# A change to a kernel

A Trainium2 kernel in raw Bass. Each change is traced through the code before it is run; then its result is given, and at the end why.

## The inputs

From the reference program:

~~~python
D_MODEL = 1024
BATCH = 1
SEQ = 256
DEPTH = 1
CHUNK = 64
Q_BLOCK = 128
ATT_HEADS = 8
ATT_HEAD_DIM = 64
ATT_WIDTH = ATT_HEADS * ATT_HEAD_DIM
IDX_HEADS = 8
IDX_DIM = 64
TOPK_MAX = 256
REL_BUCKETS = 32
REL_MAX_DIST = 1024
CONV_CH = 512
CONV_WIDTH = 31
N_BRANCH = 2
PEER_HEADS = 8
N_KEYS = 128
N_EXPERTS = N_KEYS * N_KEYS
PEER_QDIM = 256
PEER_HALF = PEER_QDIM // 2
PEER_TOPK = 16
PEER_TOKEN_BLOCK = 128
PLE_DIM = 256
EPS = 1e-6
IN_WIDTHS = (ATT_WIDTH, ATT_WIDTH, ATT_WIDTH, IDX_HEADS * IDX_DIM, IDX_DIM, IDX_HEADS, 2 * CONV_CH, N_BRANCH * D_MODEL)
IN_TOTAL = 3 * ATT_WIDTH + IDX_HEADS * IDX_DIM + IDX_DIM + IDX_HEADS + 2 * CONV_CH + N_BRANCH * D_MODEL
CTX_LEN = 256
GRID_W = 64
D_MIX = D_MODEL
D_CONV = D_MIX // 2
D_RWKV = D_MIX - D_CONV
RWKV_HEAD = 64
RWKV_HEADS = D_RWKV // RWKV_HEAD
W_LORA = 64
A_LORA = 64
G_LORA = 128
N_DIR = 2
D_FF = ((8 * D_MODEL // 3 + 127) // 128) * 128
PROJ = 3 * D_CONV + 3 * D_RWKV + W_LORA + A_LORA + G_LORA
def setup_inputs(seed=0):
    out = dict(first_inputs(seed))
    for name, value in second_inputs(seed + 1).items():
        if name != "x":
            out[name + "_2"] = value
    return out
def setup_inputs(seed=0):
    import zlib
    import numpy as np
    out = dict(_drawn_inputs(seed))
    spreads = {}
    factors = {'rel_bias': 3.026,
     'b_gate': 5.868,
     'q_norm_g': 3.935,
     'k_norm_g': 4.287,
     'conv_ln_b': 3.869,
     'ple_norm_g': 6.212,
     'ctx_2': 8.0,
     'c_ctx_2': 8.0,
     'ada_b_2': 4.541,
     'rw_w0_2': 3.631,
     'rw_w_up_2': 8.0,
     'rw_a0_2': 2.868,
     'rw_k_k_2': 24.172,
     'rw_k_a_2': 8.0,
     'rw_ln_g_2': 5.931,
     'rw_ln_b_2': 64.0,
     'ffn_conv_b_2': 40.77,
     'norm2_g_2': 3.113}
    for name, (base, spread) in spreads.items():
        noise = np.random.default_rng([zlib.crc32(name.encode()), seed]).standard_normal(out[name].shape)
        drawn = base * np.exp(spread * noise) if base else spread * noise
        out[name] = __import__('jax').numpy.asarray(drawn.astype(out[name].dtype))
    for name, factor in factors.items():
        out[name] = (out[name] * factor).astype(out[name].dtype)
    return out
~~~

## The kernel

This version passes the check below. Parts that the changes do not touch are left out, as marked.

~~~python
from contextlib import ExitStack
import math
import numpy as np
import concourse.bass as bass
from concourse import mybir
F32 = mybir.dt.float32
U32 = mybir.dt.uint32
ALU = mybir.AluOpType
ACT = mybir.ActivationFunctionType
AX_X = mybir.AxisListType.X
P = 128
T = 256
TB = T // P
D = 1024
# ... lines 15 to 43 left out
QUADS, QP = 4, 32
ADA_SLOTS = 4
WSLOTS = 2
# ... lines 47 to 53 left out
    at, out = 0, {}
# ... lines 55 to 61 left out
    at, out = 0, {}
# ... lines 63 to 70 left out
        at, w = cols[name]
# ... lines 72 to 108 left out
def weight_tiles(dram):
    order = []
    def tile(name, *parts, width=512):
        order.append((name, width, parts))
    def part(w, k0, kc, c0, n, at=0):
        return (w[k0 * P:(k0 + kc) * P, c0:c0 + n].rearrange("(k p) n -> p k n", p=P), kc, at, n)
    w = dram["w_in"]
# ... lines 116 to 119 left out
    tile("kiwi", part(w, 0, DC, KI0, 64), part(w, 0, DC, KI0, 72, 64), width=136)
    for i in range(4):
        tile(f"gate{i}", part(w, 0, DC, GATE0 + 512 * i, 512))
    for i in range(2):
        tile(f"conv_out{i}", part(dram["w_conv_out"], 0, CC, 512 * i, 512))
    for i in range(2):
        tile(f"att_out{i}", part(dram["w_att_out"], 0, CC, 512 * i, 512))
    for i in range(2):
        tile(f"mix_out{i}", part(dram["w_out"], 0, DC, 512 * i, 512))
    for i in range(4):
        tile(f"peer_q{i}", part(dram["w_peer_q"], 0, DC, 512 * i, 512))
    w = dram["w_in_2"]
    tile("ctx_k", part(w, 0, DC, K20, 512))
    tile("ctx_v", part(w, 0, DC, V20, 512))
    tile("ctx_lora", part(w, 0, DC, LORA0, 128), width=128)
    for i in range(2):
        tile(f"ple_proj{i}", part(dram["w_ple_proj"], 0, 2, 512 * i, 512))
    for i in range(2):
        tile(f"ple_gate{i}", part(dram["w_ple_gate"], 0, DC, 512 * i, 512))
    tile("x_k", part(w, 0, DC, K20, 512))
    tile("x_lora", part(w, 0, DC, LORA0, 256), width=256)
    for name, c in (("x_v", V20), ("x_r", R0), ("x_cc", CC0), ("x_cx", CX0), ("x_cb", CB0)):
        tile(name, part(w, 0, DC, c, 512))
    for i in range(2):
        tile(f"rw_out{i}", part(dram["w_out_2"], 0, DC, 512 * i, 512))
    for i in range(FC // 2):
        tile(f"up{i}", part(dram["ffn_w_up"], 0, DC, 256 * i, 256),
             part(dram["ffn_w_up"], 0, DC, DFF + 256 * i, 256, 256))
    for i in range(0, FC, 4):
        tile(f"down{i // 4}", part(dram["ffn_w_down"], i, min(4, FC - i), 0, 1024), width=1024)
    return order
def build(nc, dram, out_dram):
    SC, n_small = small_columns()
    KC, n_const = const_columns()
    tiles = weight_tiles(dram)
    tile_at = {name: i for i, (name, _, _) in enumerate(tiles)}
    with ExitStack() as ctx:
        sems = {}
        def S(name):
            if name not in sems:
                sems[name] = ctx.enter_context(nc.semaphore(name))
            return sems[name]
# ... lines 162 to 179 left out
        ring = sb("weights", [P, WSLOTS, 4096])
# ... lines 181 to 195 left out
        PS = whole(ctx.enter_context(nc.psum_tensor("psum", [P, 8, 512], F32)), [P, 8, 512])
        G = [PS[:, 2 * i:2 * i + 2, :].rearrange("p i n -> p (i n)") for i in range(2)]
# ... lines 198 to 247 left out
        dots, gelu, acts = [r.take(RING).rearrange("p (g n) -> p g n", n=GROUP) for _ in range(3)]
# ... lines 249 to 251 left out
        quad_ring = ring[:, tile_at["ple_proj0"] % WSLOTS, 1024:4096].rearrange("p (g n) -> p g n", g=QUADS - 1)
# ... lines 253 to 263 left out
        gbc = r.take(D)
        r = rest
        sc = [r.take(2 * PH * NK).rearrange("p (g n) -> p g n", g=2 * PH) for _ in range(TB)]
# ... lines 267 to 279 left out
        spread_e, spread_g = [r.take(HEADS * PK * QUADS) for _ in range(2)]
# ... lines 281 to 286 left out
        def scan_memory(full, r, free, beside=None):
# ... lines 288 to 311 left out
            if full:
                m.sG, m.sH = [r.take(512).rearrange("p (g q n) -> p g q n", g=2, q=RC) for _ in range(2)]
# ... lines 314 to 317 left out
                m.yT = tile()
            return m
        ctx_m = scan_memory(False, r, [a2[:, 0:1024], a2[:, 1024:2048]],
                            ring[:, tile_at["ctx_lora"] % WSLOTS, 1024:4096])
        ctx_end = r.at
        class Split(Region):
            def take(self, n, dt=F32):
                if self.at < after_rows < self.at + n:
                    self.at = hold
                return Region.take(self, n, dt)
        r = Split(0)
        gup = r.take(512)
        x_m = scan_memory(True, r, [r.take(1024), r.take(1024)])
        cb = r.take(1024).rearrange("p (c t) -> p c t", c=RC)
        ucc = r.take(RC * (T + 2)).rearrange("p (c t) -> p c t", c=RC)
        mixed2 = actT
        x_end = r.at
        r = Region(0)
        ffT = r.take(FC * T).rearrange("p (c t) -> p c t", c=FC)
        img = r.take(4 * (GR + 2) * (GW + 2)).rearrange("p (i y x) -> p i y x", i=4, y=GR + 2)
        facc = r.take(4 * T).rearrange("p (i t) -> p i t", i=4)
        fsil = r.take(4 * T).rearrange("p (i t) -> p i t", i=4)
        fgbc = r.take(D)
        assert r.at <= after_rows
        quad_last = Region(ctx_end).take(D)
        pT = normed[:, 0, 0:512].rearrange("p (k t) -> p k t", k=2)
        pproj = high
        sgate = Region(after_rows - 4096).take(2048).rearrange("p (b n) -> p b n", b=TB)
        ctx_m.tiles, ctx_m.wide, ctx_m.roots = ("ctx_k", "ctx_lora", "ctx_v"), G, G[0]
        x_m.tiles = ("x_k", "x_lora", "x_v")
        x_m.wide = [AUX[:, 2 * i:2 * i + 2, :].rearrange("p i n -> p (i n)") for i in range(2)]
        x_m.roots = x_m.wide[0]
        x_back = Scan()
        x_back.full, x_back.tiles, x_back.wide = x_m.full, x_m.tiles, x_m.wide
        x_back.sA, x_back.sAT, x_back.sX, x_back.sV, x_back.sB = x_m.sA, x_m.sAT, x_m.sX, x_m.sV, x_m.sB
        x_back.sG, x_back.sH = x_m.sG, x_m.sH
        x_back.k, x_back.kk, x_back.v, x_back.vtok, x_back.r = x_m.k, x_m.kk, x_m.v, x_m.vtok, x_m.r
        x_back.lora, x_back.pc, x_back.MT, x_back.N = x_m.lora, x_m.pc, x_m.MT, x_m.N
        x_back.Q, x_back.yT = x_m.Q, x_m.yT
        slot = [ring[:, tile_at[name] % WSLOTS, :].rearrange("p (i n) -> p i n", i=4) for name in ("x_cx", "x_cb")]
        tile_of = lambda a: a.rearrange("p (c t) -> p c t", c=RC)
        x_back.L, x_back.b, x_back.kd, x_back.x = [tile_of(slot[0][:, i, :]) for i in range(4)]
        x_back.y, x_back.cum, x_back.alpha, x_back.e = [tile_of(slot[1][:, i, :]) for i in range(4)]
        x_back.kappa = x_back.e
        x_back.beta, x_back.rho = cb, tile_of(ucc.rearrange("p c t -> p (c t)")[:, 0:1024])
        x_back.atok, x_back.btok, x_back.ktok = [t.rearrange("p c t -> p (c t)").rearrange("p (j n) -> p j n", j=TB)
                                                 for t in (x_back.L, x_back.x, x_back.y)]
        x_m.apart, ctx_m.apart, x_back.apart = False, False, True
        ctok = Region(after_mod + 1024).take(TB * D).rearrange("p (b n) -> p b n", b=TB)
        cnormed = keysT.rearrange("p g n -> p (g n)").rearrange("p (b n) -> p b n", b=TB)
        assert ctx_m.lora.shape[-1] and after_mod + 3 * 1024 + T <= qpT_end
        def bc(ap, *shape):
# ... lines 370 to 380 stand in the diff
                    sv_ = Solve(sp, True)
                    for who in ("pe", "act", "dve"):
                        sv_.wait(who, 3, sv_.events[who][-1])
                if name == "ctx_lora":
                    sp_ctx(sp)
                if name == "ple_proj1":
                    sp_last_tokens(sp)
                if name == "ple_gate0":
# ... lines 389 to 408 stand in the diff
            for c in range(n_chunks):
                for k in range(kc):
                    mm = nc.tensor.matmul(out[:, c * T:(c + 1) * T], w[:, k, c * P:(c + 1) * P], act[:, k, :],
                                          start=(k == 0), stop=(k == kc - 1))
            mm.then_inc(S("tile_done"), 1)
        def pe_tokens(pe, name, act):
            w, out = pe_tile(pe, name)
            kc = w.shape[1]
            for b in range(TB):
                for k in range(kc):
                    mm = nc.tensor.matmul(out[:, b * 512:(b + 1) * 512], act[:, k, b * P:(b + 1) * P], w[:, k, :],
                                          start=(k == 0), stop=(k == kc - 1))
                if b == 0 and name in HALF_TILES:
                    mm.then_inc(S("half_done"), 1)
            mm.then_inc(S("tile_done"), 1)
        HALF_TILES = ("mix_out1", "ple_gate1", "rw_out1")
        def half_product(eng, name, b):
            if b:
                return product(eng, name)
            eng.wait_ge(S("half_done"), HALF_TILES.index(name) + 1)
            return G[tile_at[name] % 2]
        def product(eng, name, chunks=4):
            i = tile_at[name]
            eng.wait_ge(S("tile_done"), i + 1)
            return G[i % 2]
        def freed(name):
            return S(f"freed{tile_at[name] % 2}")
        def feat(ps, n=4):
            return ps[:, 0:n * T].rearrange("p (c t) -> p c t", c=n)
        def toks(ps):
            return ps[:, :].rearrange("p (b n) -> p b n", b=TB)
        ACT_LOADS = ("lora", "ctx", "pT", "gup", "fg")
        def act_load(act, name, dst, src):
            if ACT_LOADS.index(name):
                act.wait_ge(S("act_load"), 16 * ACT_LOADS.index(name))
            act.dma_start(dst, src).then_inc(S("act_load"), 16)
        def act_loaded(name):
            return 16 * (ACT_LOADS.index(name) + 1)
        NORM_ORDER = ("nc",)
        def so_far(tag, per_norm, n):
            return NORM_ORDER.index(tag) * per_norm + n
        def act_norm(act, tag, src, dst, col, ready=(), gain=False):
            for b in range(1):
                for name, v in ready:
                    act.wait_ge(S(name), v)
                nc.scalar.activation(dst[:, b, :], src[:, b, :], ACT.Square,
                                     accum_out=stat[:, col + b:col + b + 1]).then_inc(S("norm_squares"), 1)
            act.wait_ge(S("norm_squares"), so_far(tag, TB, TB))
            nc.scalar.activation(stat[:, col + 2:col + 4], stat[:, col:col + 2], ACT.Sqrt, scale=1.0 / D,
                                 bias=K("eps")).then_inc(S("norm_root"), 1)
            if not gain:
                act.wait_ge(S("norm_recip"), so_far(tag, 1, 1))
                nc.scalar.activation(dst[:, 0, :], src[:, 0, :], ACT.Copy,
                                     scale=stat[:, col + 4:col + 5]).then_inc(S("normed_ok"), 1)
        def dve_norm(dve, steps, tag, src, dst, col, gain=None, ready=()):
# ... lines 464 to 493 left out
        def copy_turned(eng, tag, banks, gain, shift, dst, odd, which=None):
# ... lines 495 to 586 left out
        def pe_norm_tile(pe, tag, name, tokens=False):
# ... lines 588 to 614 left out
            mm.then_inc(S("tile_done"), 1)
# ... lines 616 to 631 left out
        def pe_project(pe):
# ... lines 633 to 650 left out
            mm.then_inc(S("tile_done"), 1)
# ... lines 652 to 724 left out
        def act_first(act):
# ... lines 726 to 739 left out
            for g, name in enumerate(("q", "k")):
# ... lines 741 to 792 left out
        def dve_first(dve, st):
# ... lines 794 to 802 left out
            def some(n):
                for _ in range(n):
# ... lines 805 to 874 left out
                st.link(nc.vector.scalar_tensor_tensor(logit[:, :, 0:n], aux_slots(n), HD ** -0.5, bias8[:, :, 0:n],
                                                       ALU.mult, ALU.add))
                st.link(nc.vector.tensor_reduce(smax, logit[:, :, 0:n], AX_X, ALU.max))
                nc.vector.tensor_tensor(logit[:, :, 0:n], logit[:, :, 0:n], bc(smax, P, AH, n),
                                        ALU.subtract).then_inc(S("lg_sub"), 1)
                dve.wait_ge(S("lg_exp"), b + 1)
                st.link(nc.vector.tensor_reduce(ssum, logit[:, :, 0:n], AX_X, ALU.add))
                st.link(nc.vector.reciprocal(ssum, ssum))
                nc.vector.tensor_tensor(logit[:, :, 0:n], logit[:, :, 0:n], bc(ssum, P, AH, n),
                                        ALU.mult).then_inc(S("lg_n"), 1)
            some(7)
            st.settle()
            for i in range(2):
                if i:
                    some(3)
                dve.wait_ge(freed("gate2"), tile_at["gate2"] // 2 + 1)
                dve.wait_ge(freed("gate3"), tile_at["gate3"] // 2 + 1)
                nc.vector.tensor_tensor(mixT[:, 4 * i:4 * i + 4, :], feat(product(dve, f"conv_out{i}")),
                                        gates[:, DC + 4 * i:DC + 4 * i + 4, :], ALU.mult).then_inc(
                                            freed(f"conv_out{i}"), 1)
            for i in range(2):
                some(3)
                nc.vector.tensor_tensor(ysq, feat(product(dve, f"att_out{i}")), gates[:, 4 * i:4 * i + 4, :],
                                        ALU.mult).then_inc(freed(f"att_out{i}"), 1)
                dve.wait_ge(freed(f"att_out{i}"), tile_at[f"att_out{i}"] // 2 + 1)
                nc.vector.tensor_tensor(mixT[:, 4 * i:4 * i + 4, :], mixT[:, 4 * i:4 * i + 4, :], ysq,
                                        ALU.add).then_inc(S("mix_ok"), 2)
                dve.wait_ge(S("mix_ok"), 2 * i + 2)
            some(10)
            add_product(dve, "mix_out", "x1", lambda: some(8))
            return mod
        bias8 = biasm.rearrange("p (s t) -> p s t", s=AH)
        def add_product(dve, name, tag, between):
            dst = xres[:, :, 0:512]
            nc.vector.tensor_tensor(dst, toks(product(dve, f"{name}0")), dst, ALU.add).then_inc(freed(f"{name}0"), 1)
            between()
            for b in range(TB):
                dst = halves_of(xres, b, 1)
                nc.vector.tensor_tensor(dst, toks(half_product(dve, f"{name}1", b))[:, b, :], dst, ALU.add).then_inc(
                    freed(f"{name}1") if b else S("norm_dve"), 1)
        def wait_freed(eng, name):
            eng.wait_ge(freed(name), tile_at[name] // 2 + 1)
        CONST_HEAD = KC["flip"][0]
        def sp_start(sp):
            sp.dma_start(xres, dram["x"].rearrange("(b p) d -> p b d", p=P)).then_inc(S("x_in"), 16)
            sp.dma_start(const[:, 0:CONST_HEAD], dram["const"][:, 0:CONST_HEAD]).then_inc(S("const_in"), 16)
            sp.dma_start(small[:, :], dram["small"]).then_inc(S("small_in"), 16)
        def pool_first(pool):
            pool.dma_start(relb, dram["rel_bias"]).then_inc(S("rel_in"), 16)
            pool.dma_start(onehot, dram["onehot"]).then_inc(S("rel_in"), 16)
            pool.wait_ge(S("rel_cp"), 1)
            pool.dma_start(scratch, hbias).then_inc(S("rel_in"), 16)
            pool.wait_ge(S("rel_in"), 48)
# ... lines 928 to 934 stand in the diff
                if j >= ADA_SLOTS:
                    pool.wait_ge(S("ada_used"), j - ADA_SLOTS + 1)
                pool.dma_start(adaw[:, j % ADA_SLOTS, :], dram["ada_wT"][j * P:(j + 1) * P, :]).then_inc(
                    S(f"ada_in{j % ADA_SLOTS}"), 16)
        def dve_modulation(dve, st):
            dve.wait_ge(S("silu_c"), 1)
            for j in range(6 * DC):
                if j == 2 * DC:
                    dve.wait_ge(S("silu_c"), 2)
                slot = j % ADA_SLOTS
                dve.wait_ge(S(f"ada_in{slot}"), 16 * (j // ADA_SLOTS + 1))
                both = j < 2 * DC
                for n in range(2 if both else 1):
                    rest = (1.0, 0.0, ALU.mult, ALU.add, modT[:, j, n:n + 1])
                    w, c = adaw[:, slot, :], silu_c[:, n, :] if both else silu_0
                    if n == both:
                        nc.vector.tensor_tensor_reduce(w, w, c, *rest).then_inc(S("ada_used"), 1)
                    else:
                        product_ = mixT[:, 4 * (j % 2):4 * (j % 2) + 4, :].rearrange("p c t -> p (c t)")
                        st.settle(1)
                        st.run(nc.vector.tensor_tensor_reduce(product_, w, c, *rest))
                    yield
        normed_rows = nc.dram_tensor("normed_rows", (T, D), F32, kind="Internal").ap()
        scratch = nc.dram_tensor("bias_rows", (AH, 3 * P), F32, kind="Internal").ap()
        PER_TURN = RING // GROUP
        TURNS = NSEL // RING
        GROUPS = PER_TURN * TURNS
        SUMS = AUX[:, 0:2, :]
        SUM_READS = 3
        assert TURNS * RING == NSEL and RING % QUADS == 0 and GROUP * 2 == QUADS
        def rows_ahead(b, t, g):
            return t * RING + (NSEL * b + g * GROUP)
        def turn_slots(b, t, first=0, count=RING):
            for k in range(first, first + count):
                n = NSEL * b + k
                yield k, n % RING, t * RING + n, t + n // RING + 1
        SELECT_PIECES = 10
        SELECT_EVERY = 8
        def score_bank(quarter, b):
            return 2 + b
        SPREAD = {what: AUX[:, 2 + i, 0:HEADS * PK] for i, what in enumerate("eg")}
        FIRST = {what: AUX[:, i, 0:HEADS * PK] for i, what in enumerate("eg")}
        def pe_spread(pe, what, turn, dst):
            pe.wait_ge(S(f"spread_{what}_in"), turn + 1)
            if turn:
                pe.wait_ge(S("sc_cp"), QUARTERS * TB)
            if turn:
                pe.wait_ge(S("eidx_ok" if what == "e" else "gates_done"), turn)
            src = spread_e if what == "e" else spread_g
            n = HEADS * PK
            for j in range(QUADS):
                mm = nc.tensor.matmul(dst[QP * j:QP * (j + 1), :], K("ident_q"), src[:, n * j:n * (j + 1)],
                                      start=True, stop=True)
            mm.then_inc(S(f"spread_{what}"), 1)
        def pe_select(pe, b, quarter):
            for _ in range(SELECT_PIECES - 1):
                yield
            for what in "eg":
                pe_spread(pe, what, QUARTERS * b + quarter, SPREAD[what])
            yield
        def quad_row(b, g):
            if b == 0:
                return (normed, high)[g // 2][:, g % 2, :]
            return quad_ring[:, g, :] if g < QUADS - 1 else quad_last
        def sp_last_tokens(sp):
            sp.wait_ge(S("normed_out"), 16)
            sp.dma_start(quad_last, normed_rows[P:2 * P]).then_inc(S("last_tokens"), 16)
        def pe_quads(pe):
            pe.wait_ge(S("last_tokens"), 16)
            pe.wait_ge(S("ckk_dve"), 3)
            for g in range(QUADS):
                if g >= 2:
                    pe.wait_ge(S("quads_cp"), g - 1)
                for i in range(2):
                    for j in range(QUADS):
                        mm = nc.tensor.matmul(G[g % 2][QP * j:QP * (j + 1), 512 * i:512 * (i + 1)],
                                              K("ident")[:, QP * g:QP * (g + 1)], quad_last[:, 512 * i:512 * (i + 1)],
                                              start=True, stop=True)
                        if i == 1:
                            mm.then_inc(S("quads_pe"), 1)
                yield
        def act_quads(act):
            product(act, "ctx_v")
            for g in range(QUADS):
                act.wait_ge(S("quads_pe"), QUADS * (QUADS if g == QUADS - 1 else g + 1))
                nc.scalar.copy(quad_row(1, g), G[g % 2]).then_inc(S("quads_cp"), 1)
                yield
        def act_quad_tokens(act, half):
            for j in range(QUADS):
                src = normed_rows[0:P].rearrange("(g t) d -> t g d", g=QUADS)
                act.dma_start((normed, high)[half][QP * j:QP * (j + 1), :, :], src[:, 2 * half:2 * half + 2, :]).then_inc(
# ... lines 1026 to 1032 stand in the diff
                pe_scores(pe, i)
            pe_spread(pe, "e", 0, FIRST["e"])
            for c in pe_features_by_chunk(pe, f"peer_q{QUARTERS - 2}", actT):
                if c == 1:
                    pe_spread(pe, "g", 0, FIRST["g"])
        def pe_scores(pe, i):
            wait_freed(pe, f"peer_q{i}")
            for b in range(TB):
                if i:
                    pe.wait_ge(S("sc_cp"), TB * (i - 1) + b + 1)
                for g in range(4 * i, 4 * i + 4):
                    mm = nc.tensor.matmul(AUX[:, score_bank(i, b), (g % 4) * P:(g % 4 + 1) * P],
                                          qpT[:, g, b * P:(b + 1) * P], keysT[:, g, :], start=True, stop=True)
                mm.then_inc(S("sc_pe"), 1)
        def pe_features_by_chunk(pe, name, act):
            w, out = pe_tile(pe, name)
            for c in range(4):
                for k in range(DC):
                    mm = nc.tensor.matmul(out[:, c * T:(c + 1) * T], w[:, k, c * P:(c + 1) * P], act[:, k, :],
                                          start=(k == 0), stop=(k == DC - 1))
                if c == 3:
                    mm.then_inc(S("tile_done"), 1)
                yield c
        def pe_late_queries(pe):
            pe_scores(pe, QUARTERS - 2)
            for _ in pe_features_by_chunk(pe, f"peer_q{QUARTERS - 1}", actT):
                yield
            pe_scores(pe, QUARTERS - 1)
            yield
        def act_queries(act):
            act_function("n2", ACT.Sqrt)
            wait_freed(act, "mix_out0")
            for b in range(TB):
                act_squares(act, "n2", b, 0)
            act_first_half(act, "n2")
            act.wait_ge(S("norm_dve"), norm_at("dve", "n2", "add0"))
            act_squares(act, "n2", 0, 1)
            act_root(act, "n2", 0)
            act_root(act, "n2", 1)
            copy_chunks(act, "n2", lambda c: C("ffn_g", c), None, 0)
            act.wait_ge(S("norm_dve"), norm_at("dve", "n2", "row1"))
            act.dma_start(normed_rows.rearrange("(b p) d -> p b d", p=P), normed).then_inc(S("normed_out"), 16)
            for i in range(QUARTERS - 2):
                act_query(act, i)
                if i == 0:
                    act.wait_ge(S("ada_used"), 6 * DC)
                act_scores(act, i)
                if i == 0:
                    act.wait_ge(S("normed_out"), 16)
                    act.wait_ge(S("chunk_pe"), chunks_before("n2") + DC)
                    for half in range(2):
                        act_quad_tokens(act, half)
            for _ in act_select(act, 0, 0):
                pass
            nc.scalar.activation(stat[:, 60:61], K("eps"), ACT.Gelu_apprx_tanh)
            act_query(act, QUARTERS - 2)
        def act_query(act, i):
            nc.scalar.copy(qpT[:, 4 * i:4 * i + 4, :], feat(product(act, f"peer_q{i}"))).then_inc(freed(f"peer_q{i}"), 1)
        def act_scores(act, i):
            for b in range(TB):
                act.wait_ge(S("sc_pe"), TB * i + b + 1)
                nc.scalar.copy(sc[b][:, 4 * i:4 * i + 4, :],
                               AUX[:, score_bank(i, b), :].rearrange("p (g n) -> p g n", n=P)).then_inc(S("sc_cp"), 1)
        def act_late_queries(act):
            act_scores(act, QUARTERS - 2)
            yield
            for _ in range(2):
                yield
            act_query(act, QUARTERS - 1)
            yield
            act_scores(act, QUARTERS - 1)
            yield
        def act_select(act, b, quarter):
            for _ in range(5):
                yield
            act.wait_ge(S("gate_sub"), QUARTERS * b + quarter + 1)
            nc.scalar.activation(tsc, tsc, ACT.Exp).then_inc(S("gate_exp"), 1)
            yield
        def dve_queries(dve, st, mod):
            wait_freed(dve, "mix_out0")
            wait_freed(dve, "mix_out1")
# ... lines 1114 to 1120 stand in the diff
                                               ALU.mult, ALU.mult).then_inc(S("norm_dve"), 1)
            for _ in mod:
                pass
            dve.wait_ge(S("ada_used"), 6 * DC)
            st.settle()
            for part, n in ((slice(0, 2 * DC), 2), (slice(2 * DC, 6 * DC), 1)):
                dst = modT[:, part, 0:n]
                bias = C("ada_b", part.start, part.stop - part.start)
                st.run(nc.vector.tensor_tensor(dst, dst, bc(bias, P, part.stop - part.start, n), ALU.add))
            st.settle()
            for g, first, n, gain in NORMS.values():
                ins = nc.vector.scalar_tensor_tensor(scaleT[:, g, :], modT[:, first + DC:first + 2 * DC, n], 1.0,
                                                     C(gain, 0, DC), ALU.add, ALU.mult)
            ins.then_inc(S("mod_ok"), 1)
            st.run(nc.vector.tensor_scalar(onemka, C("k_a", 0, RC), -1.0, 1.0, ALU.mult, ALU.add))
            st.settle()
        def dve_select(dve, st, b, quarter):
            heads = range(quarter * PH // QUARTERS, (quarter + 1) * PH // QUARTERS)
            n_h = len(heads)
            n_s = 2 * n_h
            scores = sc[b][:, 2 * heads[0]:2 * heads[-1] + 2, :]
            turn = QUARTERS * b + quarter
            dve.wait_ge(S("sc_cp"), TB * quarter + b + 1)
            for g in range(n_s):
                st.run(nc.vector.max(out=sv[:, g, 0:8], in_=scores[:, g, :]))
            st.settle()
            for g in range(n_s):
                st.run(nc.vector.max_index(out=si[:, g, 0:8], in_max=sv[:, g, 0:8], in_values=scores[:, g, :]))
                st.run(nc.vector.match_replace(out=sc2[:, g, :], in_to_replace=sv[:, g, 0:8],
                                               in_values=scores[:, g, :], imm_value=TAKEN))
            st.settle()
            yield
            for g in range(n_s):
                st.run(nc.vector.max(out=sv[:, g, 8:16], in_=sc2[:, g, :]))
            st.settle()
            yield
            for g in range(n_s):
                st.run(nc.vector.max_index(out=si[:, g, 8:16], in_max=sv[:, g, 8:16], in_values=sc2[:, g, :]))
            st.settle()
            st.link(nc.vector.tensor_copy(sif, si))
            yield
            v = sv.rearrange("p (h s) k -> p h s k", s=2)
            ix = sif.rearrange("p (h s) k -> p h s k", s=2)
            at = 0
            for a in range(PK // 2):
                n = PK // (a + 1)
                st.run(nc.vector.tensor_tensor(cs[:, :, at:at + n], v[:, :, 0, a:a + 1].to_broadcast([P, n_h, n]),
                                               v[:, :, 1, 0:n], ALU.add))
                st.run(nc.vector.scalar_tensor_tensor(ci[:, :, at:at + n],
                                                      ix[:, :, 0, a:a + 1].to_broadcast([P, n_h, n]), float(NK),
                                                      ix[:, :, 1, 0:n], ALU.mult, ALU.add))
                at += n
# ... lines 1173 to 1229 left out
        def pool_rows(pool):
            for n in range(TB * NSEL):
# ... lines 1232 to 1239 left out
                nc.gpsimd.indirect_dma_start(
                    out=rows[:, n % RING, :], out_offset=None, in_=dram["experts"],
# ... lines 1242 to 1272 left out
        def pe_group(pe, b, t, g, count):
            pe.wait_ge(S("diag_ok"), rows_ahead(b, t, g) + count)
            for i in range(2):
                for k, pos, n, filled in turn_slots(b, t, g * GROUP, count):
                    first = isinstance(t, int) and t == 0 and k < QUADS
                    last = isinstance(t, int) and t == TURNS - 1 and k >= RING - QUADS
                    mm = nc.tensor.matmul(SUMS[sum_part(k, i), i, :], diag[:, pos, :], rows[:, pos, D + 512 * i:D + 512 * (i + 1)],
                                          start=first, stop=last, skip_group_check=True)
                    if i:
                        mm.then_inc(S("row_used"), 1)
        def groups_of_rows(eng, group, b, first, last):
            while first < last:
                t, g = divmod(first, PER_TURN)
                if g or t == 0 or last - first < 2 * PER_TURN:
                    group(eng, b, t, g, GROUP)
                    first += 1
                else:
# ... lines 1290 to 1295 left out
                    first = PER_TURN * end
        def pe_rows(pe, b, first, last):
            if first == 0:
# ... lines 1299 to 1303 left out
            groups_of_rows(pe, pe_group, b, first, last)
# ... lines 1305 to 1359 left out
        def act_ple_load(act):
            act.wait_ge(S("dots_ok"), GROUPS)
            act_load(act, "pT", pT, dram["pT"].rearrange("(k p) t -> p k t", p=P))
# ... lines 1363 to 1371 left out
        def pe_ple_proj(pe):
# ... lines 1373 to 1378 left out
            for g, first in enumerate((2 * DC, 5 * DC)):
                wait_freed(pe, f"ple_proj{g}")
                for c in range(DC):
                    mm = nc.tensor.matmul(gate_bank(g)[:, c * P:(c + 1) * P],
                                          modT[:, first + c, 0:1].to_broadcast([P, P]), K("ident"), start=True, stop=True)
                mm.then_inc(S("gatebc_pe"), 1)
                yield
        def gate_bank(g):
            return G[tile_at[f"ple_proj{g}"] % 2]
        NORMS = dict(x1=(0, 0, 0, "norm1_g"), ctx=(1, 0, 1, "norm1_g"), x2=(2, 3 * DC, 0, "norm2_g"))
        def sp_ctx(sp):
            wait_freed(sp, "mix_out1")
            act_load(sp, "lora", loraup, dram["lora_up"].rearrange("d p n -> p d n"))
            sp.wait_ge(S("sc_pe"), QUARTERS * TB)
            act_load(sp, "ctx", ctok, dram["ctx"].rearrange("(b p) d -> p b d", p=P))
# ... lines 1394 to 1397 left out
        def modulated(norm):
            g, first, n, _ = NORMS[norm]
            return (lambda c: scaleT[:, g, c:c + 1]), (lambda c: modT[:, first + c, n:n + 1])
        def pe_events(full):
            e = ["A", "AT", "B"] + (["G", "H"] if full else []) + ["BV", "ST0", "S0"]
# ... lines 1403 to 1405 left out
        def dve_events(full):
            return (["A", "AT", "B", "V0"] + (["G", "H"] if full else []) + [f"V{n}" for n in range(1, SOLVE_LEVELS)]
# ... lines 1408 to 1413 left out
        class Solve:
# ... lines 1415 to 1417 left out
            def sem(self, who):
                return S(f"{self.t}_{who}_solve")
# ... lines 1420 to 1432 left out
        def woven(pieces, steps, at):
            for k, _ in enumerate(pieces):
                if k in at:
                    next(steps)
        def pe_scan_common(pe, m, t):
            yield
            for name in m.tiles:
# ... lines 1440 to 1473 left out
        def dve_scan_common(dve, st, m, t):
            wait_freed(dve, m.tiles[0])
# ... lines 1476 to 1498 left out
        def pe_direction(pe, m, t, d):
# ... lines 1500 to 1520 left out
            for i, (src, buf) in enumerate(((m.alpha, 0), (m.b, 1), (m.kd, 0))):
# ... lines 1522 to 1530 left out
        def act_direction(act, m, t, d):
# ... lines 1532 to 1534 left out
            for h, (dst, bias) in enumerate(((m.L, "w0"), (m.b, "a0"))):
# ... lines 1536 to 1627 left out
        def pe_pair(pe, m, t, d, j):
# ... lines 1629 to 1636 left out
            def products(order, dst, at, left, right, n=64):
                for k, (g, c, q) in enumerate(order):
# ... lines 1639 to 1677 left out
            for k, (g, c, q) in enumerate(four):
# ... lines 1679 to 1687 left out
            if full:
                for k, (g, c, q) in enumerate(four):
# ... lines 1690 to 1693 left out
                for k, (g, c, q) in enumerate(four):
# ... lines 1695 to 1781 left out
        def pe_chain(pe, m, t):
# ... lines 1783 to 1785 left out
            for step in range(NCH):
                for d in range(2):
                    pe.wait_ge(S(t + "hist"), 2 * step + d if step else 1)
                    for q in range(RC):
                        for g in range(2):
                            part = slice(64 * g, 64 * g + 64)
                            mm = nc.tensor.matmul(G[d][part, q * HD:(q + 1) * HD], m.MT[part, d, q, chunk_of(d, step), :],
# ... lines 1793 to 1796 left out
        def dve_chain(dve, st, m, t):
# ... lines 1798 to 1804 left out
            for step in range(NCH):
                for d in range(2):
                    dve.wait_ge(S(t + "chain"), 2 * (2 * step + d + 1))
                    ps = G[d][:, 0:RC * HD].rearrange("p (q n) -> p q n", q=RC)
# ... lines 1809 to 1816 left out
        def pe_ctx_in(pe):
# ... lines 1818 to 1836 left out
            for name, n_chunks in (("ctx_k", 4), ("ctx_v", 4), ("ctx_lora", 1)):
                w, out = pe_tile(pe, name)
                for c in range(n_chunks):
                    for k in range(DC):
                        mm = nc.tensor.matmul(out[:, c * T:(c + 1) * T], w[:, k, c * P:(c + 1) * P], actT[:, k, :],
                                              start=(k == 0), stop=(k == DC - 1))
                        if c == n_chunks - 1 and k == DC - 1:
                            mm.then_inc(S("tile_done"), 1)
# ... lines 1845 to 1847 left out
        def act_ctx_in(act):
            act.wait_ge(S("mod_ok"), 1)
            act.wait_ge(S("tile_done"), tile_at["peer_q3"] + 1)
# ... lines 1851 to 1855 left out
            for _ in range(8):
                yield
            nc.scalar.copy(ctx_m.k, feat(product(act, "ctx_k"))).then_inc(freed("ctx_k"), 1)
            for _ in range(5):
# ... lines 1860 to 1870 left out
        def dve_ctx_in(dve, st):
            dve.wait_ge(S("tile_done"), tile_at["peer_q3"] + 1)
# ... lines 1873 to 1879 left out
        def all_of(steps):
            for _ in steps:
# ... lines 1882 to 1913 left out
        def pe_chunks(pe, name):
            w, out = pe_tile(pe, name)
            for c in range(4):
# ... lines 1917 to 1919 left out
                if c == 3:
                    mm.then_inc(S("tile_done"), 1)
# ... lines 1922 to 1928 left out
        def act_x_in(act):
# ... lines 1930 to 1951 left out
            act_load(act, "gup", gup, dram["g_up"])
        def dve_x_in(dve, st):
# ... lines 1954 to 1963 left out
            for _ in range(3):
# ... lines 1965 to 1985 left out
        def pe_y(pe):
            m = x_m
            pe.wait_ge(S("xhist"), 1 + 2 * NCH)
            for q in range(RC):
                for c in range(NCH):
                    at = q * T + c * CH
                    for d in range(2):
                        for g in range(2):
                            part = slice(64 * g, 64 * g + 64)
                            mm = nc.tensor.matmul(G[g][part, at:at + CH], m.hist[part, chunk_of(d, c), d, q, :],
# ... lines 1996 to 2024 left out
            out_steps(pairs[TB * RC:]).then_inc(S("tile_done"), 1)
# ... lines 2026 to 2031 left out
        GV = G[1 - tile_at["rw_out0"] % 2]
# ... lines 2033 to 2047 left out
        def dve_y(dve, st):
            m = x_m
            for g in range(2):
                part = slice(64 * g, 64 * g + 64)
                dve.wait_ge(S("y_pe"), g + 1)
                st.run(nc.vector.tensor_tensor(m.yT[part], m.yT[part], feat(G[g])[part], ALU.add))
# ... lines 2054 to 2097 left out
        def pe_ff(pe):
# ... lines 2099 to 2105 left out
            for i in range(n_tiles - 2):
                w, _ = pe_tile(pe, f"down{i}", buffer=False)
# ... lines 2108 to 2112 left out
                mm.then_inc(S("tile_done"), 1)
            pe.wait_ge(S("ff_ok"), FC)
            late = []
            for i in (n_tiles - 2, n_tiles - 1):
                w, _ = pe_tile(pe, f"down{i}", buffer=False)
# ... lines 2118 to 2126 left out
        def act_ff(act):
# ... lines 2128 to 2138 left out
            act_load(act, "fg", fgbc, dram["final_g"].partition_broadcast(P))
# ... lines 2140 to 2212 left out
        def sp_end(sp):
            for step, b, cols in (("out0", 0, slice(0, D)), ("out1_0", 1, slice(0, 512)), ("out1_1", 1, slice(512, D))):
                sp.wait_ge(S("norm_dve"), norm_at("dve", "n6", step))
                sp.dma_start(out_dram[b * P:(b + 1) * P, cols], normed[:, b, cols]).then_inc(S("out"), 16)
            sp.wait_ge(S("out"), 16 * 3)
        order = []
        def stage(pe=None, act=None, dve=None, pieces=1):
            order.append(("stage", dict(pe=pe, act=act, dve=dve), pieces))
        def scan_stages(m, t):
# ... lines 2222 to 2224 left out
            def in_turns(steps, counts):
                for n in counts:
                    for _ in range(n):
# ... lines 2228 to 2251 left out
        pieces = [[] for _ in range(SELECT_EVERY * (n_first - 1) + SELECT_PIECES)]
        for i, f in enumerate(beside):
            for k in range(f["pieces"]):
                pieces[SELECT_EVERY * i + k].append((i, k))
# ... lines 2256 to 2258 left out
        early.append(scan.pop(0))
        early.append(dict(pe=pe_quads, act=act_quads, pieces=QUADS))
        turn = SELECT_EVERY * (SPREAD_BEFORE - 2) + SELECT_PIECES
        for f in early:
            for k in range(f["pieces"]):
                pieces[turn].append((len(beside), k))
                turn += 1
            beside.append(f)
        assert turn <= len(pieces)
        for k in range(QUARTERS + 1):
            pieces[k].append((len(beside), k))
        beside.append(dict(pe=pe_late_queries, act=act_late_queries, pieces=QUARTERS + 1))
# ... lines 2271 to 2273 left out
        for i, f in enumerate(beside[n_first:], n_first):
            for k in range(f["pieces"]):
                if k in f.get("joined", ()):
                    pieces[-1].append((i, k))
                else:
                    pieces.append([(i, k)])
            pieces += [[]] * f.get("rest", 0)
        n_groups = TB * GROUPS
        pieces[GROUPS + 4].append((len(beside), 0))
        beside.append(dict(act=act_ple_load, pieces=1))
        pieces[-1].append((len(beside), 0))
        beside.append(dict(act=act_block0_squares, pieces=1))
        assert len(pieces) < n_groups, len(pieces)
        order.append(("beside", beside, pieces))
# ... lines 2288 to 2302 left out
        def run_order(engine, call, rows_of, rows_end):
            for kind, *what in order:
                if kind == "stage":
                    functions, _ = what
                    if functions[engine] is not None:
                        for _ in call(functions[engine]) or ():
# ... lines 2309 to 2311 left out
                going = [call(f[engine]) if f.get(engine) is not None and f["pieces"] > 1 else f.get(engine)
# ... lines 2313 to 2315 left out
                while turn < n_groups:
                    b, first = divmod(turn, GROUPS)
# ... lines 2318 to 2320 left out
                    else:
                        last = first + 1
                    rows_of(b, first, last)
# ... lines 2324 to 2326 left out
                    if last == GROUPS:
                        if b + 1 == TB:
                            rows_end(b)
                        else:
                            assert last == first + 1
                            ended = b
                    for i, k in pieces[at] if 0 <= at < len(pieces) else ():
# ... lines 2334 to 2336 left out
                        elif going[i] is not None:
                            for _ in call(going[i]) or ():
                                pass
                    turn += last - first
        block = ctx.enter_context(nc.Block())
        @block.sync
        def _(sp):
            sp_start(sp)
            sp_weights(sp)
            sp_end(sp)
        @block.tensor
        def _(pe):
            run_order("pe", lambda f: f(pe), lambda b, i, j: pe_rows(pe, b, i, j), lambda b: None)
        @block.scalar
        def _(act):
            run_order("act", lambda f: f(act), lambda b, i, j: groups_of_rows(act, act_group, b, i, j), lambda b: None)
        @block.vector
        def _(dve):
# ... lines 2355 to 2358 left out
        def _(pool):
            pool_first(pool)
            pool_rows(pool)
def kernel(**inputs):
# ... lines 2363 to 2370 left out
        at, n = C_[name]
# ... lines 2372 to 2374 left out
    put("ffn_g", cols(a["ffn_norm_g"][0]))
# ... lines 2376 to 2393 left out
    arrays = {
# ... lines 2395 to 2400 left out
        "ffn_norm_g": a["ffn_norm_g"][0],
# ... lines 2402 to 2414 left out
    dram = {k: nc.dram_tensor("in_" + k, v.shape, F32, kind="ExternalInput").ap() for k, v in arrays.items()}
    out = nc.dram_tensor("out", (T, D), F32, kind="ExternalOutput").ap()
    build(nc, dram, out)
    r = run_bass_kernel_spmd(nc, [{"in_" + k: v for k, v in arrays.items()}], core_ids=[0])
    return r.results[0]["out"].reshape(1, T, D)
~~~

## The check

Each version is built for the chip and then run in the instruction-level simulator with its race detector on. The run must end, and the outputs must be finite and agree with the reference within bounds. A version can fail by a data race, a semaphore race, a deadlock, NaN or inf, wrong values, a read of memory that it has not written, or a refusal by the build. The simulator fills memory that was never written with NaN and refuses most reads of bytes that still belong to an earlier tile.

## Change 1, to the kernel above

~~~diff
--- before.py
+++ after.py
@@ -370,11 +370,17 @@
             while len(ap.shape) < len(shape):
                 ap = ap.unsqueeze(len(ap.shape))
             return ap.to_broadcast(list(shape))
-        n_parts = [0, 0]
+        UPPER_HALF = ("att_out0", "att_out1")
+        def upper_half(name):
+            return 2048 if name in UPPER_HALF else 0
+        def landed(i):
+            return S("landed_upper" if upper_half(tiles[i][0]) else f"landed{i % WSLOTS}")
+        n_parts = {}
         landed_at = []
-        for i, (_, _, parts) in enumerate(tiles):
-            n_parts[i % WSLOTS] += len(parts)
-            landed_at.append(16 * n_parts[i % WSLOTS])
+        for i, (name, _, parts) in enumerate(tiles):
+            at = upper_half(name) or i % WSLOTS
+            n_parts[at] = n_parts.get(at, 0) + len(parts)
+            landed_at.append(16 * (len(UPPER_HALF) if upper_half(name) else n_parts[at]))
         def sp_weights(sp):
             for i, (name, width, parts) in enumerate(tiles):
                 if name == "rw_out0":
@@ -389,20 +395,22 @@
                     sp.wait_ge(S("cdone"), 1)
                     sp.wait_ge(S("dots_ok"), TB * GROUPS)
                 if i >= WSLOTS:
-                    sp.wait_ge(S("tile_done"), i - WSLOTS + 1)
+                    sp.wait_ge(S("tile_done"), i - (2 * WSLOTS if name in UPPER_HALF else WSLOTS) + 1)
                 for view, kc, at, n in parts:
-                    dst = ring[:, i % WSLOTS, 0:kc * width].rearrange("p (k n) -> p k n", n=width)
-                    sp.dma_start(dst[:, :, at:at + n], view).then_inc(S(f"landed{i % WSLOTS}"), 16)
+                    first = upper_half(name)
+                    dst = ring[:, i % WSLOTS, first:first + kc * width].rearrange("p (k n) -> p k n", n=width)
+                    sp.dma_start(dst[:, :, at:at + n], view).then_inc(landed(i), 16)
                 if i == 0:
                     sp.dma_start(const[:, CONST_HEAD:], dram["const"][:, CONST_HEAD:]).then_inc(S("const_rest"), 16)
         def pe_tile(pe, name, buffer=True):
             i = tile_at[name]
             _, width, parts = tiles[i]
-            pe.wait_ge(S(f"landed{i % WSLOTS}"), landed_at[i])
+            pe.wait_ge(landed(i), landed_at[i])
             if buffer and i >= 2:
                 pe.wait_ge(S(f"freed{i % 2}"), i // 2)
             kc = parts[0][1]
-            return ring[:, i % WSLOTS, 0:kc * width].rearrange("p (k n) -> p k n", n=width), G[i % 2]
+            first = upper_half(name)
+            return ring[:, i % WSLOTS, first:first + kc * width].rearrange("p (k n) -> p k n", n=width), G[i % 2]
         def pe_features(pe, name, act, n_chunks=4):
             w, out = pe_tile(pe, name)
             kc = w.shape[1]
@@ -928,7 +936,7 @@
             overlap = bass.AP(scratch.tensor, 0, [[1, P], [3 * P, AH], [1, T]])
             pool.dma_start(toepf.rearrange("p (s t) -> p s t", s=AH), overlap).then_inc(S("rel_in"), 16)
             pool.dma_start(keysT, dram["keysT"]).then_inc(S("keys_in"), 16)
-            pool.dma_start(gbc, dram["ffn_norm_g"].partition_broadcast(P)).then_inc(S("gbc_in"), 16)
+            pool.dma_start(gbc, dram["ffn_norm_g"].partition_broadcast(P)).then_inc(S("keys_in"), 16)
             pool.wait_ge(S("chunk_pe"), DC)
             pool.dma_start(silu_c.rearrange("p n k -> p (n k)"), dram["cc"].partition_broadcast(P)).then_inc(S("c_in"), 16)
             for j in range(6 * DC):
@@ -1026,7 +1034,7 @@
                     S(f"quad_in{half}"), 16)
         def pe_queries(pe):
             pe_norm_tile(pe, "n2", "peer_q0")
-            pe.wait_ge(S("keys_in"), 16)
+            pe.wait_ge(S("keys_in"), 32)
             for i in range(QUARTERS - 2):
                 if i:
                     pe_features(pe, f"peer_q{i}", actT)
@@ -1114,7 +1122,7 @@
             dve_squares(dve, "n2", normed_flat[:, 0:512])
             dve_diagonals(dve, "n2")
             copy_chunks(dve, "n2", lambda c: C("ffn_g", c), None, 1)
-            dve.wait_ge(S("gbc_in"), 16)
+            dve.wait_ge(S("keys_in"), 32)
             dve.wait_ge(S("chunk_pe"), chunks_before("n2") + DC)
             for b in range(TB):
                 nc.vector.scalar_tensor_tensor(normed[:, b, :], xres[:, b, :], root_of("n2", b), gbc,
~~~

### Trace

1. Hunks in the diff's order.
- Tables: adds `UPPER_HALF`, `upper_half`, `landed(i)` and a dict `n_parts`, and recomputes `landed_at`. `att_out0/1` move to a new semaphore `landed_upper`.
- `sp_weights`: for the two att tiles the `tile_done` wait is reduced by 2, the destination starts at ring column 2048, and the increment goes to `landed(i)`.
- `pe_tile`: the wait and the returned view follow the same start.
- `pool_first`: the `gbc` load increments `keys_in` instead of `gbc_in`.
- `pe_queries` and `dve_queries`: both now wait `keys_in` ≥ 32.

2. Tile order. The printed order is gate0..3, conv_out0/1, att_out0/1, mix_out0/1. Call conv_out0's index c; its absolute value depends on left-out lines. Then gate2 = c-2, gate3 = c-1, conv_out1 = c+1, att_out0 = c+2, att_out1 = c+3, mix_out0 = c+4, mix_out1 = c+5. With `WSLOTS = 2`, gate2, conv_out0, att_out0 and mix_out0 share slot c%2. The four others share the second slot.

3. Widths. A slot has 4096 fp32 columns. The conv and att tiles have CC = 512/128 = 4 chunks of 512, so 2048 columns each. Conv holds 0..2047, att holds 2048..4095, and 2048+2048 = 4096 ends exactly at the slot's edge. Gate and mix tiles take 8·512 = 4096, the whole slot. The rearranged slice is 2048 long with n = 512, giving k = 4, which matches both the source view and the activation chunks.

4. Does att_out0 overwrite gate2 while PE reads it? The wait becomes `tile_done` ≥ (c+2)-4+1 = c-1. `product` waits i+1 for tile i, so c-1 means gate2 (index c-2) has finished. Before that, SP has already waited c for conv_out1, which covers gate3. MATMULs complete in program order, so the increment on gate2's last matmul covers its earlier ones. Columns 2048..4095 of gate2 are dead by then.

5. att_out1 waits (c+3)-4+1 = c, gate3 done. Its write covers the upper half of gate3's slot. conv_out1, perhaps still being loaded or read there, lies in the lower half, so no byte is shared.

6. Next overwrite. mix_out0 is not in `UPPER_HALF`: it waits (c+4)-2+1 = c+3, so att_out0 (index c+2) has finished. PE passed conv_out0 earlier, so both halves are dead. mix_out1 waits c+4, att_out1 done. The DMA-to-DMA overwrites are also ordered: PE waited for each landing before the matmuls whose count SP awaits.

7. `landed_upper`. Both att DMAs may be in flight together on one semaphore. The Trainium skill's DMA page warns that engines finish independently, so an intermediate count can mix two transfers. Could att_out0 be read on a count filled partly by att_out1? `landed_at` is 16·`len(UPPER_HALF)` = 32 for both tiles. Each has one part, so the total ever added is 32. Reaching 32 requires every increment of both, so neither wait can pass early.

8. Does waiting for both loads create a cycle? att_out0 on PE now needs att_out1 loaded. That load needs only `tile_done` ≥ c, which gate3 supplies before PE reaches conv_out0. SP's named special cases are rw_out0, ctx_lora, ple_proj1, ple_gate0 and the one printed with `cdone`. The line selecting that last case is left out, but the printed stage waits for `dots_ok`, well after attention. The `att_load` path depends on no att result, so there is no cycle here.

9. `landed0/1` counts. `upper_half(name) or i % WSLOTS` gives 2048, 0 or 1; `0 or 0` gives 0 and `0 or 1` gives 1, so keys do not clash. The att parts leave the slot counts and their increments leave the slot semaphores together. If conv_out0 expects 16n, mix_out0 expects 16(n+1), matched by one DMA. Step 8's `att_load` is only a label for the att tile's load; the code has no such name. Could mix_out0's increments reach a wait for conv_out0? mix_out0 is issued only after att_out0 finishes, after PE passed the conv_out0 wait.

10. Variables. `first` is local in both functions. In `sp_weights`, `at` is the loop's own local. At build level the new `at` and `name` are plain integers and strings; the printed nested functions that use these names bind their own. No printed line uses another `landed` or reads `n_parts` as a list.

11. Other occupants of the upper half. `quad_ring` takes columns 1024..4095 of ple_proj0's slot, and `ctx_m` uses ctx_lora's slot. Both belong to stages after peer_q, while att tiles are gone by mix_out. Lines 181-195 and 249-251 are left out, so an alias there cannot be inspected. No printed line puts anything in the upper half between gate and mix.

12. `keys_in`. Pool issues keysT, then gbc, each adding 16, neither behind a new wait. Total 32. The PE wait and the DVE wait both ask 32, so a mixture of partial completions cannot satisfy either before both have landed. The diff raises PE's former 16 to 32. `gbc` is read by `scalar_tensor_tensor` after DVE's 32, and keysT is read in `pe_scores` after PE's 32. Pool reaches both DMAs after `rel_cp` and `rel_in` ≥ 48 as before, so there is no new dependence on later PE work. No printed wait on `gbc_in` remains.

13. Semaphore total: `landed_upper` is added and `gbc_in` vanishes, net zero. No tensor grows, and no compute operand changes engine or memory.

14. PSUM and activation operands: `pe_tile` still returns `G[i % 2]` after the `freed` wait, so bank reuse is unchanged. An earlier weight load does not let PE start writing a bank earlier than its evacuation.

15. Weighing. The riskiest new access is the att_out0 DMA into columns 2048..4095 while conv_out0 is live. It is closed by `tile_done` ≥ c-1 together with the disjoint halves. The shared semaphores close on their full totals of 32. What remains is a hidden alias or a hidden use of a changed name. A pass is forecast.

Verdict before the run: it passes the check (chance of passing: 92 in 100).

### Result

The version passed the check.

## Why change 1 passed

A near version failed with a semaphore race:

~~~text
SemaphoreRace: PE (I-669) waits for semaphore $105 landed1 >= 96, which can be met by SP (I-78) (incremented it to 96) and also by SP (I-82) (incremented it to 112): on hardware the wait may pass after either.
~~~

From that version to this one (the hunks that bear on the fault; 3 others are left out):

~~~diff
--- before.py
+++ after.py
@@ -371,12 +371,15 @@
                 ap = ap.unsqueeze(len(ap.shape))
             return ap.to_broadcast(list(shape))
-        n_parts = [0, 0]
-        landed_at = []
-        for i, (_, _, parts) in enumerate(tiles):
-            n_parts[i % WSLOTS] += len(parts)
-            landed_at.append(16 * n_parts[i % WSLOTS])
         UPPER_HALF = ("att_out0", "att_out1")
         def upper_half(name):
             return 2048 if name in UPPER_HALF else 0
+        def landed(i):
+            return S("landed_upper" if upper_half(tiles[i][0]) else f"landed{i % WSLOTS}")
+        n_parts = {}
+        landed_at = []
+        for i, (name, _, parts) in enumerate(tiles):
+            at = upper_half(name) or i % WSLOTS
+            n_parts[at] = n_parts.get(at, 0) + len(parts)
+            landed_at.append(16 * (len(UPPER_HALF) if upper_half(name) else n_parts[at]))
         def sp_weights(sp):
             for i, (name, width, parts) in enumerate(tiles):
@@ -397,5 +400,5 @@
                     first = upper_half(name)
                     dst = ring[:, i % WSLOTS, first:first + kc * width].rearrange("p (k n) -> p k n", n=width)
-                    sp.dma_start(dst[:, :, at:at + n], view).then_inc(S(f"landed{i % WSLOTS}"), 16)
+                    sp.dma_start(dst[:, :, at:at + n], view).then_inc(landed(i), 16)
                 if i == 0:
                     sp.dma_start(const[:, CONST_HEAD:], dram["const"][:, CONST_HEAD:]).then_inc(S("const_rest"), 16)
@@ -403,5 +406,5 @@
             i = tile_at[name]
             _, width, parts = tiles[i]
-            pe.wait_ge(S(f"landed{i % WSLOTS}"), landed_at[i])
+            pe.wait_ge(landed(i), landed_at[i])
             if buffer and i >= 2:
                 pe.wait_ge(S(f"freed{i % 2}"), i // 2)
~~~

The weak point is the early refill. `att_out0` and `att_out1` now wait for a `tile_done` value 2 lower, so each may be in flight with the conv_out tile of its slot. Columns 2048 to 4095 keep the bytes apart. The counts are kept apart by `S("landed_upper" if upper_half(tiles[i][0]) else f"landed{i % WSLOTS}")`. Both att waits ask `16 * len(UPPER_HALF)` = 32, the full total of two one-part loads.

The near version sent the att loads to `landed{i % WSLOTS}`. Its message has PE's wait for `landed1` >= 96 met by I-78 (to 96) or I-82 (to 112). I-82 is likely the att load and I-78 the conv_out load of that slot; the message names no tile. The message gives the rule, and the Trainium skill's DMA page gives its ground: transfers complete in pieces on engines that finish independently, so increments of a second DMA can fill the first one's count.

The same rule covers `keys_in`. Two DMAs add 16 each and both readers wait for 32.

On a chip. No chip run of this version is shown, and a pass in the simulator leaves that open.

The trace in hindsight. The forecast was right. Steps 7 and 9 decide it: 32 is the full total on `landed_upper`, and the att loads leave the slot semaphores; step 12 does the same for `keys_in`. Step 8 is false in "The `att_load` path": the code has no such name, as step 9 corrects. Step 10's "bind their own" rests on left-out lines for `pieces[at]` in `run_order`. Step 8 is also false in counting the `cdone` wait as a case apart from ple_gate0 whose selecting line is left out: that wait is line 389, directly under the printed `if name == "ple_gate0":`. This leaves its conclusion standing, since ple_gate0 comes well after attention. Step 11 rests partly on left-out lines, for possible aliases of the ring. The passing run settles what was left open for the check. The slot sums 2048 + 2048 = 4096 and the waits c-1 and c recount correctly.

To carry over. When a DMA into a disjoint part of a buffer is allowed to start before the previous load's reader has passed its wait and before that load has landed, check that the two do not share a semaphore with an intermediate threshold; sharing is sound where every waiter asks for the full total of all the DMAs on it.
